# A change to a kernel

A Trainium2 kernel in Tile. Each change is traced through the code before it is run; then its result is given, and at the end why.

## The inputs

From the reference program:

~~~python
D_MODEL = 1024
BATCH = 1
SEQ = 256
DEPTH = 2
GRID_W = 64
CTX_LEN = 256
EPS = 1e-6
ROPE_THETA = 10000.0
A_HEADS = 4
A_DH = 64
A_W = A_HEADS * 2 * A_DH
Q_BLOCK = 128
B_GROUPS = 4
B_GW = 128
B_W = B_GROUPS * B_GW
POOL_WINDOWS = (2, 4, 8, 16)
C_HEADS = 8
C_DH = 64
C_W = C_HEADS * C_DH
NA_ROWS = 8
NA_COLS = 16
D_GROUPS = 4
D_GW = 128
D_W = D_GROUPS * D_GW
CHUNK = 128
N_BRANCH = 4
FFN_HIDDEN = ((8 * D_MODEL // 3 + 255) // 256) * 256
OFF_AQ = 0
OFF_AK = OFF_AQ + A_W
OFF_AV = OFF_AK + A_W
OFF_B = OFF_AV + A_W
OFF_CQ = OFF_B + B_W
OFF_CK = OFF_CQ + C_W
OFF_CV = OFF_CK + C_W
OFF_DU = OFF_CV + C_W
OFF_DV = OFF_DU + D_W
OFF_G = OFF_DV + D_W
IN_COLS = OFF_G + N_BRANCH * D_MODEL
BRANCH_WIDTHS = (A_W, B_W, C_W, D_W)
MIX_W = A_W + B_W + C_W + D_W
kernel_name = 'hybrid_gated_branch_diffusion_block'
_drawn_inputs = setup_inputs
def setup_inputs(seed: int = 0) -> dict:
    key = jax.random.key(seed)
    ks = jax.random.split(key, 24)
    f32 = jnp.float32
    D = D_MODEL
    L = DEPTH
    def nrm(k, shape, scale):
        return jax.random.normal(k, shape, f32) * scale
    return {
        'x': nrm(ks[0], (BATCH, SEQ, D), 1.0),
        'c': nrm(ks[1], (BATCH, D), 1.0),
        'ctx': nrm(ks[2], (BATCH, CTX_LEN, D), 1.0),
        'c_ctx': nrm(ks[3], (D,), 1.0),
        'w_mod': nrm(ks[4], (L, D, 6 * D), 0.5 * D ** -0.5),
        'b_mod': nrm(ks[5], (L, 6 * D), 0.02),
        'norm1_g': 1.0 + nrm(ks[6], (L, D), 0.02),
        'w_in': nrm(ks[7], (L, D, IN_COLS), D ** -0.5),
        'a_qk_g': 1.0 + nrm(ks[8], (L, 2, A_DH), 0.02),
        'a_lambda': nrm(ks[9], (L, 4, A_DH), 0.1),
        'a_subln_g': 1.0 + nrm(ks[10], (L, 2 * A_DH), 0.02),
        'b_pool_w': nrm(ks[11], (L, B_GROUPS, B_GW, B_GW), B_GW ** -0.5),
        'b_pool_s': 1.0 + nrm(ks[12], (L, B_W), 0.1),
        'c_qk_g': 1.0 + nrm(ks[13], (L, 2, C_DH), 0.02),
        'c_rpb': nrm(ks[14], (L, C_HEADS, 2 * NA_ROWS - 1, 2 * NA_COLS - 1), 0.5),
        'd_vn_g': 1.0 + nrm(ks[15], (L, D_W), 0.02),
        'd_ws': nrm(ks[16], (L, D_GROUPS, CHUNK, CHUNK), CHUNK ** -0.5),
        'd_bs': 1.0 + nrm(ks[17], (L, D_GROUPS, CHUNK), 0.02),
        'w_branch': nrm(ks[18], (L, MIX_W, D), A_W ** -0.5),
        'w_out': nrm(ks[19], (L, D, D), D ** -0.5),
        'norm2_g': 1.0 + nrm(ks[20], (L, D), 0.02),
        'w_gu': nrm(ks[21], (L, D, 2 * FFN_HIDDEN), D ** -0.5),
        'w_down': nrm(ks[22], (L, FFN_HIDDEN, D), FFN_HIDDEN ** -0.5),
    }
def setup_inputs(seed=0):
    import zlib
    import numpy as np
    out = dict(_drawn_inputs(seed))
    spreads = {}
    factors = {'norm1_g': 5.513,
     'a_qk_g': 8.0,
     'a_lambda': 8.0,
     'a_subln_g': 64.0,
     'b_pool_s': 2.809,
     'c_qk_g': 8.0,
     'c_rpb': 8.0,
     'd_vn_g': 8.0,
     'd_bs': 8.0,
     'norm2_g': 7.14}
    for name, (base, spread) in spreads.items():
        noise = np.random.default_rng([zlib.crc32(name.encode()), seed]).standard_normal(out[name].shape)
        drawn = base * np.exp(spread * noise) if base else spread * noise
        out[name] = __import__('jax').numpy.asarray(drawn.astype(out[name].dtype))
    for name, factor in factors.items():
        out[name] = (out[name] * factor).astype(out[name].dtype)
    return out
~~~

## The kernel

This version passes the check below. Parts that the changes do not touch are left out, as marked.

~~~python
import math
from contextlib import ExitStack
from itertools import islice
import numpy as np
import concourse.bass as bass
import concourse.tile as tile
from concourse import mybir
from concourse._compat import with_exitstack
F32 = mybir.dt.float32
F32R = mybir.dt.float32r
I32 = mybir.dt.int32
BF16 = mybir.dt.bfloat16
# ... lines 13 to 17 left out
P = 128
D = 1024
KD = D // P
SEQ = 256
CTX = 256
DEPTH = 2
GRID_W = 64
EPS = 1e-6
HID = 2816
NHT = HID // P
POOL_WINDOWS = (2, 4, 8, 16)
COL_A, COL_B, COL_C, COL_DU, COL_DV, COL_G = 0, 1536, 2048, 3584, 4096, 4608
OFF_AQ, OFF_AK, OFF_AV, OFF_CQ, OFF_CK, OFF_CV, OFF_DV = range(0, 7 * 512, 512)
OFF_B, OFF_DU, OFF_G = 0, 512, 1024
MASKED = -1.0e30
N_SLOT = 13
@with_exitstack
def hybrid_block(ctx: ExitStack, tc: tile.TileContext, t: dict, out: bass.AP):
# ... lines 36 to 38 left out
    wraw = ctx.enter_context(tc.tile_pool(name="wraw", bufs=4))
    wsp = ctx.enter_context(tc.tile_pool(name="wsp", bufs=3))
    slot = ctx.enter_context(tc.tile_pool(name="slot", bufs=N_SLOT))
    tmp = ctx.enter_context(tc.tile_pool(name="tmp", bufs=4))
    atp = ctx.enter_context(tc.tile_pool(name="atp", bufs=6))
    ptp = ctx.enter_context(tc.tile_pool(name="ptp", bufs=4))
    stk = ctx.enter_context(tc.tile_pool(name="stk", bufs=1))
# ... lines 46 to 57 left out
    def quad(name, shape):
        return ptp.tile(shape, F32, tag="q", name=name)
# ... lines 60 to 62 left out
        return atp.tile([P, 512], F32, tag="at", name=name)
    def new_slot(name, dt=F32):
        return slot.tile([P, 4, 512], dt, tag="S", name=name)
# ... lines 66 to 68 left out
    def new_pair(name, n_tok):
        if n_tok > SEQ:
            return new_slot(name + "_hi", F32R), new_slot(name + "_lo", F32R)
        both = slot.tile([P, 2, 4, SEQ], F32R, tag="S", name=name)
# ... lines 73 to 75 left out
    def weave(main, *fillers):
        owed = [0.0] * len(fillers)
        for _ in main:
            for n, (f, rate) in enumerate(fillers):
                owed[n] += rate
                while owed[n] >= 1.0:
                    owed[n] -= 1.0
                    if next(f, 0) is None:
                        continue
                    owed[n] = -1.0e9
    def drain(f):
        for _ in f:
            pass
    deferred = []
    def defer(f, wait):
        deferred.append([wait, f])
# ... lines 92 to 102 left out
    def lo_of(o, full, hi):
        return nc.vector.tensor_tensor(o, full, hi.bitcast(F32), op=ALU.subtract)
# ... lines 105 to 132 left out
        h = smb.tile([P, 32], F32, tag="nh", name="nr_h")[:, :n]
# ... lines 134 to 137 left out
        for _ in range(3):
# ... lines 139 to 150 left out
                wf = wraw.tile([P, 1024], F32, tag="wraw", name="w_mod")
# ... lines 152 to 165 left out
    def first_load(part):
        ws = []
        for k0 in range(0, KD, 4):
            w = slot.tile([P, 2, 4, 256], F32, tag="S", name="w_mod0")
            for v in range(2):
                nc.sync.dma_start(w[:, v], t["w_mod"][k0 // 4, 4 * v + part])
            ws.append(w)
        return ws
    def first_conditioning(part, ws):
        ps = aux("ps_mod")
        for k in range(KD):
            for v in range(2):
                j = 64 * v + 32 * (k % 2)
                mm(ps[j:j + 32, :256], csil[:, k, :], ws[k // 4][:, v, k % 4, :], k < 2, k >= KD - 2)
# ... lines 180 to 185 left out
        k0 = 2 * part
        for s in range(2):
            nc.vector.tensor_tensor(mcol[0][:, 0:2, s, k0:k0 + 2], view[:, s], bcol[0][:, 0:2, k0:k0 + 2], op=ALU.add)
    def gate_row(l, vec, s):
        g = quad("gate_row", [P, 2, 512])
        r = mscr[l, vec // 3, s * D:(s + 1) * D].rearrange("(o h n) -> o h n", o=1, h=2)
        nc.sync.dma_start(g, r.to_broadcast([P, 2, 512]))
        return g
    def split_weights(src, into=None):
        _, nk, nc_ = src.shape
        raw = wraw.tile([P, 1024], F32, tag="wraw", name="w_raw")
        rv = raw[:, :nk * nc_].rearrange("p (k n) -> p k n", k=nk)
        nc.sync.dma_start(rv, src)
        if into is None:
            hi = wsp.tile([P, 1024], F32R, tag="whi", name="w_hi")
            lo = wsp.tile([P, 1024], F32R, tag="wlo", name="w_lo")
            hv = hi[:, :nk * nc_].rearrange("p (k n) -> p k n", k=nk)
            lv = lo[:, :nk * nc_].rearrange("p (k n) -> p k n", k=nk)
        else:
            hv, lv = into
# ... lines 206 to 217 stand in the diff
            k0, hv, lv = held[order[n]]
            for i in group:
                for k in range(2):
                    ah, al = act(k0 + k, i)
                    mm(banks[i], ah, hv[:, k, :], n == 0 and k == 0, False)
                    mm(banks[i], ah, lv[:, k, :], False, False)
                    mm(banks[i], al, hv[:, k, :], False, n == n_k // 2 - 1 and k == 1)
                if n == n_k // 2 - 1:
                    consume(i, banks[i])
        up = list(range(n_k // 2))
        late = up[-2:] if pairs else []
        for n in up:
            into = kept() if first is not None and given is None and n < n_k // 2 - 2 else None
            hv, lv = split_weights(w[n, col // 512], into) if given is None else given[n]
            held.append((2 * n, hv, lv))
            flush(len(groups[0]) // 2)
            if n not in late:
                products(n, groups[0], up)
            yield
        for i in groups[0] if late else []:
            for n in late:
                products(n, [i], up)
            yield
        for group in groups[1:]:
            for n in up:
                flush(len(group) // 2)
                products(n, group, up[::-1] if not ahead else up)
                yield
    def by_token_wide(w, col, act, n_k, tiles, consume):
        banks = {i: bank(f"pw{i}") for i in tiles}
        for n in range(n_k // 2):
            c0 = col // 256
            raw = wraw.tile([P, 1024], F32, tag="wraw", name="w_raw")
            nc.sync.dma_start(raw.rearrange("p (c k n) -> p c k n", c=2, k=2),
                              w[n // 2, c0:c0 + 2, :, n % 2 * 2:n % 2 * 2 + 2].rearrange("c p k n -> p c k n"))
            hi = wsp.tile([P, 1024], F32R, tag="whi", name="w_hi")
            lo = wsp.tile([P, 1024], F32R, tag="wlo", name="w_lo")
            nc.scalar.copy(hi, raw)
            lo_of(lo, raw, hi)
            hv, lv = (x.rearrange("p (c k n) -> p c k n", c=2, k=2) for x in (hi, lo))
# ... lines 258 to 269 left out
    def split_pair(w, cols, n, kept=False, later=False):
# ... lines 271 to 274 left out
    def split_pair_now(w, cols, n, kept, later):
        raw = wraw.tile([P, 1024], F32, tag="wraw", name="w_raw")
# ... lines 277 to 279 left out
        if kept:
            both = slot.tile([P, 2, 1024], F32R, tag="S", name="keep")
            hi, lo = both[:, 0], both[:, 1]
        else:
            hi = wsp.tile([P, 1024], F32R, tag="whi", name="w_hi")
            lo = wsp.tile([P, 1024], F32R, tag="wlo", name="w_lo")
# ... lines 286 to 291 left out
    def by_token_pair(w, cols, act, n_k, tiles, consume, first=None, given=()):
        groups = [tiles] if first is None else [first, [i for i in tiles if i not in first]]
        banks = {i: bank(f"pg{i}") for i in tiles}
        held = []
        def products(n, group, begin, end):
            hv, lv = held[n]
            for i in group:
                o = banks[i].rearrange("p (c n) -> p c n", c=2)
                for k in range(2):
                    ah, al = act(2 * n + k, i)
                    mm(o, ah, hv[:, :, k, :], begin and k == 0, False)
                    mm(o, ah, lv[:, :, k, :], False, False)
                    latest[0] = mm(o, al, hv[:, :, k, :], False, end and k == 1).ins
                if end:
                    consume(i, banks[i])
        up = list(range(n_k // 2))
        for n in up:
            if n < len(given):
                held.append(given[n])
            else:
                held.append(split_pair(w, cols, n))
            flush(1)
            products(n, groups[0], n == 0, n == up[-1])
            yield
        for group in groups[1:]:
            for n in up:
                flush(1)
                products(n, group, n == 0, n == up[-1])
                yield
    def by_feature(w, col, act, n_k, n_tok, consume):
        ps = [bank(f"pf{j}")[:, :n_tok] for j in range(2)]
        for k0 in range(0, n_k, 4):
            hv, lv = split_weights(w[k0 // 4, col // 256])
            flush(2 if n_tok > SEQ else 1)
            for j in range(2):
                feature_products(ps[j], hv, lv, act, k0, n_k, j, 0, n_tok)
# ... lines 328 to 330 left out
    def feature_products(o, hv, lv, act, k0, n_k, j, a, b, begin=None, end=None):
        c = slice(j * P, (j + 1) * P)
        begin = k0 == 0 if begin is None else begin
        end = k0 + 4 == n_k if end is None else end
        for k in range(4):
            ah, al = act(k0 + k)
# ... lines 337 to 352 stand in the diff
                    feature_products(banks[n][j], hv, lv, act, k0, 8, j, SEQ, n_tok)
                yield
        for n, k0, hv, lv in held[::-1]:
            flush(2 if n_tok > SEQ else 1)
            for j in range(2):
                feature_products(banks[n][j], hv, lv, act, k0, 8, j, 0, SEQ, k0 == 4, k0 == 0)
            if n == 0 and k0 == 0:
                for m, (_, _, consume) in enumerate(cols):
                    for j in range(2):
                        consume(j, banks[m][j])
            yield
    def modulated(l, g_name, v_shift, v_scale, res):
        gcol = small("gcol", KD)
        nc.sync.dma_start(gcol, t[g_name][l])
        hs, ls = [], []
        n, ms, a = {}, {}, {}
        def squares(s, i, hf):
            if hf == 0:
                ms[s, i] = asmall("ms", 2)
# ... lines 372 to 383 stand in the diff
                ls.extend(new_slot(f"h_lo{i}", F32R) for i in range(2))
            if s not in a:
                a[s] = asmall("mod_a", KD)
            ka, kb = ks[0], ks[-1] + 1
            nc.vector.scalar_tensor_tensor(a[s][:, ka:kb], mcol[l][:, v_scale, s, ka:kb], 1.0, gcol[:, ka:kb], op0=ALU.add, op1=ALU.mult)
            for k0 in ks[::2]:
                pt = aux("ps_nT")
                for u in range(2):
                    for i in range(2):
                        nc.tensor.transpose(pt[:, u * 256 + i * P:u * 256 + (i + 1) * P], n[s, i][:, (k0 + u) * P:(k0 + u + 1) * P], ident)
                full = work("h_full")
                for u in range(2):
                    nc.scalar.activation(full[:, u * 256:(u + 1) * 256], pt[:, u * 256:(u + 1) * 256], AF.Identity,
                                         bias=mcol[l][:, v_shift, s, k0 + u:k0 + u + 1], scale=a[s][:, k0 + u:k0 + u + 1])
                fv = full.rearrange("p (u n) -> p u n", u=2)
                hd = hs[k0 // 4][:, k0 % 4:k0 % 4 + 2, s * 256:(s + 1) * 256]
                ld = ls[k0 // 4][:, k0 % 4:k0 % 4 + 2, s * 256:(s + 1) * 256]
                nc.scalar.copy(hd, fv)
                lo_of(ld, fv, hd)
        def put_tile(s, i, ks):
# ... lines 404 to 406 left out
            if s not in a:
                a[s] = asmall("mod_a", KD)
                nc.vector.scalar_tensor_tensor(a[s], mcol[l][:, v_scale, s], 1.0, gcol, op0=ALU.add, op1=ALU.mult)
            pts = [aux("ps_nT")[:, :2 * P] for _ in range(2)]
            full = work("h_full")
            t0 = s * 256 + i * P
            hd = hs[ks[0] // 4][:, :, t0:t0 + P]
            part = lambda u: (full[:, u * P:(u + 1) * P], pts[u // 2][:, u % 2 * P:(u % 2 + 1) * P],
                              a[s][:, ks[u]:ks[u] + 1], mcol[l][:, v_shift, s, ks[u]:ks[u] + 1])
            def turn():
                for u in range(4):
                    nc.tensor.transpose(part(u)[1], n[s, i][:, ks[u] * P:(ks[u] + 1) * P], ident)
# ... lines 419 to 423 left out
                for u in range(2, 4):
                    o, x, scale, shift = part(u)
                    nc.vector.scalar_tensor_tensor(o, x, scale, shift.to_broadcast([P, P]), op0=ALU.mult, op1=ALU.add)
            fv = full.rearrange("p (u n) -> p u n", u=4)
# ... lines 428 to 433 stand in the diff
    def moving_of(hs, ls, n_tok):
        return lambda k: (hs[k // 4][:, k % 4, :n_tok], ls[k // 4][:, k % 4, :n_tok])
    def qk_consumer(name, qk, op, row, which=None, wait=2, groups=((0, 1, 2, 3),)):
        ready = {}
        def consume(i, ps):
            group = [g for g in groups if i in g][0]
            n = awork("qn")
            nc.scalar.copy(n, ps)
            sq = work("sq")
            nc.scalar.activation(sq, ps, AF.Square, scale=0.125)
            if group not in ready:
                ready[group] = smb.tile([P, 32], F32, tag="ms", name="hms"), smb.tile([P, 32], F32, tag="rs", name="hrs"), []
            ms, rs_all, scales = ready[group]
            j = 8 * group.index(i)
            nc.vector.tensor_reduce(ms[:, j:j + 8], sq.rearrange("p (g d) -> p g d", g=8), axis=AX.X, op=ALU.add)
            rs = rs_all[:, j:j + 8]
            def scale():
                n3 = n.rearrange("p (g d) -> p g d", g=8)
                nc.vector.tensor_tensor(n3, n3, rs.unsqueeze(2).to_broadcast([P, 8, 64]), op=ALU.mult)
                if which is not None and i < 2:
                    cg, sg = op["rope", which]
                    w = work("qw")
                    for b in range(2):
                        sgb = sg[:, i, :].rearrange("p (a b e) -> p a b e", a=2, b=2)[:, :, b, :]
                        w4 = w.rearrange("p (g a b e) -> p g a b e", g=8, a=2, b=2)[:, :, :, b, :]
                        n4 = n.rearrange("p (g a b e) -> p g a b e", g=8, a=2, b=2)[:, :, :, 1 - b, :]
                        nc.vector.tensor_tensor(w4, n4, sgb.unsqueeze(1).to_broadcast([P, 8, 2, 16]), op=ALU.mult)
                    nc.vector.tensor_tensor(n3, n3, cg[:, i:i + 1, :].to_broadcast([P, 8, 64]), op=ALU.mult)
                    nc.vector.tensor_tensor(n, n, w, op=ALU.add)
                defer(flip, wait)
            def flip():
                if name not in qk:
                    qk[name] = new_slot(name)
                pt = aux("ps_qT")
                for f in range(4):
                    nc.tensor.transpose(pt[:, f * P:(f + 1) * P], n[:, f * P:(f + 1) * P], ident)
                o = qk[name][:, :, i * P:(i + 1) * P]
                if which is not None and i < 2:
                    nc.scalar.copy(o, pt.rearrange("p (f n) -> p f n", f=4))
                else:
                    nc.scalar.activation(o, pt.rearrange("p (f n) -> p f n", f=4), AF.Copy, scale=op["gqc"][:, row:row + 1])
            scales.append(scale)
            if len(scales) == len(group):
                rsqrt_rows(rs_all[:, :8 * len(group)], ms[:, :8 * len(group)])
                for f in scales:
                    defer(f, wait)
        return consume
# ... lines 481 to 486 left out
    def stacked(qT, kT, hp, n_q):
        qs = stk.tile([P, 2, 512], F32R, tag="qs", name="q_stack")[:, :, :n_q]
        ks = stk.tile([P, 2, 512], F32R, tag="ks", name="k_stack")
# ... lines 490 to 498 left out
    def score(o, parts, c, qt, k0, n_key):
        qs, ks, ql = parts
# ... lines 501 to 503 left out
    def diff_attention(qT, kT, v, tiles, y_hi, y_lo, nlam, gsub):
        nt = len(tiles)
        st = {}
        def keys(qt):
            return (0, 4) if qt < 2 else (2, 2)
        def scores(h, qt):
            k0, nk = keys(qt)
# ... lines 511 to 530 left out
        def flip(h, qt):
            nk = keys(qt)[1]
# ... lines 533 to 539 left out
        def values(h, qt):
            k0, nk = keys(qt)
# ... lines 542 to 549 left out
        def finish(h):
# ... lines 551 to 555 left out
            rs = asmall("u_rs", nt)
# ... lines 557 to 561 left out
        def put(h):
            u = st.pop(("y", h))
            pt = aux("ps_yT")[:, :nt * P]
            for qt in range(nt):
                nc.tensor.transpose(pt[:, qt * P:(qt + 1) * P], u[:, qt * P:(qt + 1) * P], ident)
            hd = y_hi[:, h, :nt * P]
            nc.scalar.activation(hd, pt, AF.Copy, scale=gsub)
            nc.vector.scalar_tensor_tensor(y_lo[:, h, :nt * P], pt, gsub, hd.bitcast(F32), op0=ALU.mult, op1=ALU.subtract)
# ... lines 570 to 572 left out
        end = (nt - 1)
# ... lines 574 to 588 left out
    def head_attention(l, qT, kT, v, tiles, y_hi, y_lo):
        st = {}
        def keys(qt):
            return (0, 4) if qt < 2 else (2, 2)
        def scores(h, qt):
            hp = h // 2
            k0, nk = keys(qt)
# ... lines 596 to 610 left out
        def flip(h, qt):
            nk = keys(qt)[1]
# ... lines 613 to 619 left out
        def values(hp, s):
            k0, nk = keys(2 * s)
            pts = [st.pop(("pT", 2 * hp + c, s)) for c in range(2)]
            po = aux("ps_co")[:, :256]
            for k in range(nk):
                for c in range(2):
                    h = 2 * hp + c
                    mm(po[64 * c:64 * c + 64, :], v[:, k0 + k, h * 64:(h + 1) * 64], pts[c][:, k, :], k == 0, k == nk - 1)
            hd = y_hi[:, hp, s * 256:s * 256 + 256]
            nc.scalar.copy(hd, po)
            lo_of(y_lo[:, hp, s * 256:s * 256 + 256], po, hd)
        def stack(hp):
            b = quad("bias", [P, 2, 6, 64])
# ... lines 633 to 635 left out
            st["bias"] = b
            st["parts"] = stacked(qT, kT, hp, len(tiles) * P)
        units = []
        for hp in range(4):
            units.append(("stack", hp))
            for s in range(len(tiles) // 2):
# ... lines 642 to 653 left out
    def load_res(src, name):
        r = slot.tile([P, 2, D], F32, tag="S", name=name)
        nc.sync.dma_start(r, src.rearrange("(i p) d -> p i d", p=P))
        return r
    xscr = dscr.tile([SEQ, D], F32, name="xscr")
    later = []
    def cond_steps():
        while later:
            yield from conditioning(*later[0])
# ... lines 663 to 668 stand in the diff
    for l in range(DEPTH):
        last = l == DEPTH - 1
        lam_init = 0.8 - 0.6 * math.exp(-0.3 * l)
        n_tok = SEQ if last else SEQ + CTX
        tiles = [0, 1] if last else [0, 1, 2, 3]
        streams = [0] if last else [0, 1]
        w_in, w_inf = t["w_in"][l], t["w_inf"][l]
        op = {}
        def small_operands():
# ... lines 678 to 691 left out
            turn = quad("turn", [P, 2, 2, 2, 64])
# ... lines 693 to 697 left out
        if l == 0:
            res = [load_res(t["x"], "res_x"), load_res(t["ctx"], "res_c")]
# ... lines 700 to 702 left out
            hs, ls, squares, norm, put = modulated(l, "norm1_g", 0, 1, res)
            for s in range(2):
                for i in range(2):
                    squares(s, i, 0)
                    squares(s, i, 1)
                    norm(s, i)
            def quarters():
                loaded = [first_load(0), first_load(1)]
                for part in range(4):
                    if part in (1, 2):
                        loaded.append(first_load(part + 1))
                    first_conditioning(part, loaded[part])
                    for s in range(2):
                        put(s, range(2 * part, 2 * part + 2))
# ... lines 717 to 719 left out
                        small_operands()
                    yield
            begin = quarters()
            next(begin)
        else:
# ... lines 725 to 731 stand in the diff
        def merge_by_token(n, br, yh, yl):
            if n == 0:
                acc.append(slot.tile([P, 2, D], F32, tag="S", name="acc"))
            if n == 3:
                for i in range(2):
                    h, lo = new_pair(f"ac{i}", n_tok)
                    ac_hi.append(h)
                    ac_lo.append(lo)
            for half_ in range(2):
                cols = slice(half_ * 512, half_ * 512 + 512)
# ... lines 742 to 745 left out
                yield from by_token_wide(w_inf, OFF_G + br * D + half_ * 512, st, KD, tiles, gate)
                def merge(i, ps):
                    a = acc[0][:, i, cols]
# ... lines 749 to 753 left out
                yield from by_token_wide(t["w_branch"][l, br:br + 1], half_ * 512,
                                         lambda k, i: (yh[:, k, i * P:(i + 1) * P], yl[:, k, i * P:(i + 1) * P]), 4, tiles, merge)
# ... lines 756 to 768 left out
        def merge_branch(n, br, yh, yl):
            if last:
# ... lines 771 to 774 left out
            if n == 3:
                for i in range(2):
                    h, lo = new_pair(f"ac{i}", n_tok)
                    ac_hi.append(h)
                    ac_lo.append(lo)
            for d0 in range(0, KD, 2):
# ... lines 781 to 784 left out
                yield from by_feature(w_inf, OFF_G + br * D + d0 * P, mv, KD, n_tok, gate)
# ... lines 786 to 797 left out
                yield from by_feature(t["w_branch"][l, br:br + 1], d0 * P,
                                      lambda k: (yh[:, k, :n_tok], yl[:, k, :n_tok]), 4, n_tok, merge)
        qk = {}
        wait = 2
        def mixing():
# ... lines 803 to 806 left out
            lpr = work("lpr")[:, :128].rearrange("p (a d) -> p a d", a=2)
            av4 = al.rearrange("p (a b) d -> p a b d", a=2)
            nc.vector.tensor_tensor(lpr, av4[:, :, 0, :], av4[:, :, 1, :], op=ALU.mult)
            nc.vector.tensor_reduce(lp, lpr, axis=AX.X, op=ALU.add)
            nc.scalar.activation(lp, lp, AF.Exp)
# ... lines 812 to 818 stand in the diff
                if n:
                    mixing()
                yield from part
        weave(a_proj(), (begin, 1.0 if l == 0 else 1.3))
        ya_hi, ya_lo = new_pair("ya", n_tok)
        def a_attn():
            while deferred:
                yield
            yield from diff_attention(qk["aq"], qk["ak"], qk["av"], tiles, ya_hi, ya_lo, op["nlam"], op["gsub"])
        def d_branch():
            vD = new_slot("vD")
            mix = quad("mix", [P, 2, 4, P])
# ... lines 831 to 833 left out
            def dv_consumer(i, ps):
# ... lines 835 to 837 left out
                rs = small("drs", 1)
                rsqrt_eps(rs, ms)
                nc.vector.tensor_scalar_mul(vD[:, i, :], ps, rs)
            yield from by_token(w_in, OFF_DV, st, KD, tiles, dv_consumer)
            yd_hi, yd_lo = new_pair("yd", n_tok)
            for g0 in (0, 2):
                uD = quad("uD", [P, 2, 512])
                yield from by_feature(w_inf, OFF_DU + g0 * P, mv, KD, n_tok,
                                      lambda j, ps: nc.scalar.copy(uD[:, j, :n_tok], ps))
                for g in (g0, g0 + 1):
                    ps = aux("ps_sv")[:, :n_tok]
                    for i in tiles:
                        mm(ps[:, i * P:(i + 1) * P], vD[:, i, g * P:(g + 1) * P], wst[:, g, :], True, True)
                    y = work("yd")[:, :n_tok]
                    nt = len(tiles)
# ... lines 853 to 855 left out
                    nc.scalar.copy(yd_hi[:, g, :n_tok], y)
# ... lines 857 to 863 left out
        def c_proj():
            yield from by_token(w_in, OFF_CQ, st, KD, tiles, qk_consumer("cq", qk, op, 4, None, wait, (tuple(tiles),)))
            yield from by_token(w_in, OFF_CK, st, KD, [0, 1, 2, 3], qk_consumer("ck", qk, op, 5, None, wait))
            yield from by_token(w_in, OFF_CV, st, KD, [0, 1, 2, 3], keep_consumer("cv", qk))
        weave(c_proj(), (f, 0.6 if last else 1.5))
        drain(f)
# ... lines 870 to 875 left out
        def b_products():
            yb.extend(new_pair("yb", n_tok))
            held = slot.tile([P, 4, SEQ + P], F32, tag="S", name="pool_c")
# ... lines 879 to 884 left out
                    bufs = slot.tile([P, 3, 2, SEQ + 16], F32, tag="S", name="pool")
# ... lines 886 to 903 left out
            def project(pair):
                yb_hi, yb_lo = yb[:2]
                both = aux("ps_pw") if ns == 1 else None
                for g in pair:
                    ps = aux("ps_pw") if ns > 1 else both[:, g % 2 * SEQ:g % 2 * SEQ + SEQ]
# ... lines 909 to 911 left out
            for g0 in (2, 0):
                cs = [window(g0), window(g0 + 1)]
                yield from by_feature(w_inf, OFF_B + g0 * P, mv, KD, n_tok, lambda j, ps: cs[j](j, ps))
            yb.append(project)
        def b_merge():
            for n, pair in enumerate(((2, 3), (0, 1))):
                defer(lambda pair=pair: yb[2](pair), n + 1)
            yield from merge_branch(2, 1, yb[0], yb[1])
        f = c_attn()
        if last:
            weave(b_products(), (f, 0.9))
            weave(merge_branch(1, 0, ya_hi, ya_lo), (f, 0.9))
            weave(b_merge(), (f, 0.9))
        else:
            weave(merge_branch(1, 0, ya_hi, ya_lo), (f, 2.0))
            drain(f)
            weave(b_products(), (cond, 0.85))
            weave(b_merge(), (cond, 0.85))
        drain(f)
        weave(merge_branch(3, 2, yc_hi, yc_lo), (cond, 0.85))
# ... lines 932 to 956 stand in the diff
                def consume(i, ps):
                    s, ii = i // 2, i % 2
                    y = work("rs_y")
                    nc.vector.tensor_tensor(y, ps, rows[s][:, nh, :], op=ALU.mult)
                    rr = res[s][:, ii, nh * 512:(nh + 1) * 512]
                    nc.vector.tensor_tensor(rr, rr, y, op=ALU.add)
                    if not final:
                        return
                    if nxt is None:
                        nc.sync.dma_start(out[i * P:(i + 1) * P, nh * 512:(nh + 1) * 512], rr)
                    else:
                        nxt[2](s, ii, nh)
                return consume
# ... lines 970 to 979 stand in the diff
                first_pairs.append(both)
                for _ in range(4):
                    next(products)
                low()
                norm(0, 0)
                for _ in range(3):
                    next(products)
                a, b = (put.tile(0, 0, range(k0, k0 + 4)) for k0 in (0, 4))
                a[0](), b[0]()
                a[1](), a[2](), a[3](), b[1](), b[2](), b[3](), a[4]()
                next(products)
                b[4]()
                norm(0, 1)
                first_pairs.append(split_pair(t["w_gu"][l], (0, NHT // 2), 3))
                drain(products)
                for _ in range(3):
                    next(g)
                a, b = (put.tile(0, 1, range(k0, k0 + 4)) for k0 in (0, 4))
                a[0](), b[0]()
                a[1](), a[2](), a[3](), b[1](), b[2](), a[4]()
                behind.extend([b[3]().ins, b[4]().ins])
                for _ in range(5):
                    next(g)
        if l == 0:
# ... lines 1004 to 1022 stand in the diff
                hid = []
                def act_h(k, i):
                    x = hid[k // 4]
                    return x[:, k % 4, 0, i * P:(i + 1) * P], x[:, k % 4, 1, i * P:(i + 1) * P]
                for h0 in range(p0, p1, 2):
                    if (h0 - p0) % 4 == 0:
                        hid.append(slot.tile([P, 4, 2, n_tok], F32R, tag="S", name="hid"))
                    prods = {}
                    def gated(i, ps):
                        sl = work("silu")[:, :256]
                        nc.scalar.activation(sl, ps[:, :256], AF.Silu)
                        if not prods:
                            prods["both"] = awork("prod")
                        p_ = prods["both"][:, i * 256:i * 256 + 256]
                        nc.vector.tensor_tensor(p_, sl, ps[:, 256:], op=ALU.mult)
                    def turn(prods=prods, x=hid[-1], j=(h0 - p0) % 4):
                        pt = aux("ps_hT")
                        pr = prods["both"]
# ... lines 1041 to 1044 left out
                        hd = x[:, j:j + 2, 0, :]
                        nc.scalar.copy(hd, pv)
                        lo_of(x[:, j:j + 2, 1, :], pv, hd)
                    yield from by_token_pair(t["w_gu"][l], (h0 // 2, NHT // 2 + h0 // 2), st2, KD, tiles, gated,
                                             [0] if h0 == 0 else None, first_pairs if h0 == 0 else ())
# ... lines 1050 to 1056 stand in the diff
                def act_h(k, i):
                    x = hid[k // per]
                    return x[:, k % per, 0, i * P:(i + 1) * P], x[:, k % per, 1, i * P:(i + 1) * P]
                for h0 in range(p0, p1, 2):
                    sl = {}
                    if (h0 - p0) % per == 0:
                        hid.append(slot.tile([P, per, 2, n_tok], F32R, tag="S", name="hid"))
                    def act(j, ps):
                        sl[j] = work("silu")[:, :n_tok]
                        nc.scalar.activation(sl[j], ps, AF.Silu)
                    def prod(j, ps):
                        h = h0 - p0 + j
                        nc.vector.tensor_tensor(sl[j], sl[j], ps, op=ALU.mult)
                        hd = hid[h // per][:, h % per, 0, :]
                        nc.scalar.copy(hd, sl[j])
# ... lines 1072 to 1105 stand in the diff
    nf = 16
    inv = (f(10000.0) ** (-np.arange(nf, dtype=f) / f(nf))).astype(f)
    ar = (tok // GRID_W).astype(f)[:, None] * inv
    ac = (tok % GRID_W).astype(f)[:, None] * inv
    ang = np.concatenate([ar, ar, ac, ac], axis=-1).astype(f)
# ... lines 1111 to 1115 left out
    col = np.arange(GRID_W)
    w0 = np.clip(col - 8, 0, GRID_W - 16)
    ok = (col[None, :] >= w0[:, None]) & (col[None, :] < w0[:, None] + 16)
# ... lines 1119 to 1125 left out
def _laid_out(i):
    a = {k: np.asarray(v) for k, v in i.items()}
    f = np.float32
    col8 = lambda v: v.reshape(DEPTH, KD, P).transpose(0, 2, 1)
    col4 = lambda v: v.reshape(DEPTH, 4, P).transpose(0, 2, 1)
    cc = np.stack([a["c"][0], a["c_ctx"]], axis=-1).reshape(KD, P, 2).transpose(1, 0, 2)
    swap = lambda v: v.reshape(DEPTH, 2, 2, 16)[:, :, ::-1].reshape(DEPTH, 64)
    aqk, cqk = a["a_qk_g"], a["c_qk_g"]
    qk = np.stack([aqk[:, 0], swap(aqk[:, 0]), aqk[:, 1], swap(aqk[:, 1]), cqk[:, 0], cqk[:, 1]], axis=1)
    col = np.arange(GRID_W)
    dc = np.clip(col[None, :] - col[:, None] + 15, 0, 30)
# ... lines 1137 to 1139 left out
    def pieces(w, nk, nc_):
        m, k, n = w.shape
        return w.reshape(m, k // (nk * P), nk, P, n // nc_, nc_).transpose(0, 1, 4, 3, 2, 5)
    by_token = lambda w: pieces(w, 2, 512)
    by_feature = lambda w: pieces(w, 4, 256)
    w_in = a["w_in"]
# ... lines 1146 to 1170 left out
~~~

## The check

Each version is built for the chip and then run in the instruction-level simulator with its race detector on. The run must end, and the outputs must be finite and agree with the reference within bounds. A version can fail by a data race, a semaphore race, a deadlock, NaN or inf, wrong values, a read of memory that it has not written, or a refusal by the build. The simulator fills memory that was never written with NaN and refuses most reads of bytes that still belong to an earlier tile. Tile gives a tile its slot at its first write; tiles of one tag take their slots in the order in which the code first writes them, while other ready work may be reordered; a deadlock over slots is found when the kernel is built.

## Change 1, to the kernel above

~~~diff
--- before.py
+++ after.py
@@ -206,12 +206,21 @@
         nc.scalar.copy(hv, rv)
         lo_of(lv, rv, hv)
         return hv, lv
+    def split_steps(src, into=None):
+        _, nk, nc_ = src.shape
+        raw = wraw.tile([P, 1024], F32, tag="wraw", name="w_raw")
+        rv = raw.rearrange("p (k n) -> p k n", k=nk)
+        nc.sync.dma_start(rv, src)
+        if into is None:
+            into = wsp.tile([P, 1024], F32R, tag="whi", name="w_hi"), wsp.tile([P, 1024], F32R, tag="wlo", name="w_lo")
+        hv, lv = (x.rearrange("p (k n) -> p k n", k=nk) for x in into)
+        return (hv, lv), lambda: nc.scalar.copy(hv, rv), lambda: lo_of(lv, rv, hv)
     behind = []
     def kept():
         both = slot.tile([P, 2, 2, 512], F32R, tag="S", name="keep")
         return both[:, 0], both[:, 1]
     def by_token(w, col, act, n_k, tiles, consume, first=None, ahead=False, pairs=False, given=None):
-        groups = [tiles] if first is None else [first, [i for i in tiles if i not in first]]
+        groups = [tiles] if first is None else first if isinstance(first[0], list) else [first, [i for i in tiles if i not in first]]
         banks = {i: bank(f"pt{i}") for i in tiles}
         held = []
         def products(n, group, order):
@@ -337,16 +346,12 @@
             mm(o[:, a:b], hv[:, k, c], ah[:, a:b], begin and k == 0, False)
             mm(o[:, a:b], hv[:, k, c], al[:, a:b], False, False)
             mm(o[:, a:b], lv[:, k, c], ah[:, a:b], False, end and k == 3)
-    def by_feature_pair(cols, act, n_tok):
+    def by_feature_pair(cols, act, n_tok, given):
         banks = [[bank(f"pf{j}")[:, :n_tok] for j in range(2)] for _ in cols]
         held = []
         for n, (w, col, _) in enumerate(cols):
             for k0 in (0, 4):
-                into = None
-                if n == 0:
-                    kept = slot.tile([P, 2, 4, 256], F32R, tag="S", name="keep")
-                    into = kept[:, 0], kept[:, 1]
-                hv, lv = split_weights(w[k0 // 4, col // 256], into)
+                hv, lv = given[len(held)]
                 held.append((n, k0, hv, lv))
                 flush(2 if n_tok > SEQ else 1)
                 for j in range(2):
@@ -372,12 +377,16 @@
             c = slice(hf * 512, hf * 512 + 512)
             nc.scalar.activation(work("n_sq"), res[s][:, i, c], AF.Square, scale=1.0 / math.sqrt(D), accum_out=ms[s, i][:, hf:hf + 1])
         def norm(s, i):
+            norm_of(s, i)()
+        def norm_of(s, i):
             m = ms[s, i]
             rs = asmall("rs", 1)
             nc.vector.scalar_tensor_tensor(rs, m[:, 0:1], EPS, m[:, 1:2], op0=ALU.add, op1=ALU.add)
             nc.gpsimd.tensor_tensor(rs, rs, half[:, :1], op=ALU.pow)
-            n[s, i] = quad("n_tok", [P, D])
-            nc.vector.tensor_scalar_mul(n[s, i], res[s][:, i, :], rs)
+            def norm_apply():
+                n[s, i] = quad("n_tok", [P, D])
+                nc.vector.tensor_scalar_mul(n[s, i], res[s][:, i, :], rs)
+            return norm_apply
         def put(s, ks):
             if not hs:
                 hs.extend(new_slot(f"h_hi{i}", F32R) for i in range(2))
@@ -428,6 +437,7 @@
             return (turn, scalar_half, vector_half, lambda: nc.scalar.copy(hd, fv),
                     lambda: lo_of(ls[ks[0] // 4][:, :, t0:t0 + P], fv, hd))
         put.tile = put_tile
+        norm.of = norm_of
         return hs, ls, squares, norm, put
     def stationary_of(hs, ls):
         return lambda k, i: (hs[k // 4][:, k % 4, i * P:(i + 1) * P], ls[k // 4][:, k % 4, i * P:(i + 1) * P])
@@ -663,6 +673,7 @@
             done.add(later.pop(0))
     cond = cond_steps()
     done = set()
+    ak_done, ak_products = [], []
     def need(l, gi):
         while (l, gi) not in done:
             next(cond)
@@ -725,7 +736,7 @@
             small_operands()
             hs, ls = begin_next
             nc.sync.dma_start(xscr.rearrange("(i p) d -> p i d", p=P), res[0])
-            begin = put_x
+            begin = iter(())
         st = stationary_of(hs, ls)
         mv = moving_of(hs, ls, n_tok)
         acc, ac_hi, ac_lo = [], [], []
@@ -812,7 +823,12 @@
             nc.vector.tensor_tensor(nlam, lp[:, 1:2], lp[:, 0:1], op=ALU.subtract)
             nc.vector.tensor_scalar(nlam, nlam, 1.0, -lam_init, op0=ALU.mult, op1=ALU.add)
         def a_proj():
-            yield from by_token(w_in, OFF_AK, st, KD, [0, 1, 2, 3], qk_consumer("ak", qk, op, 2, 1, wait, ((2, 3), (0, 1)) if last else ((0, 1, 2, 3),)), None if l == 0 else [2, 3], True)
+            keys_done = qk_consumer("ak", qk, op, 2, 1, wait, ((2, 3), (0, 1)) if last else ((0, 1, 2, 3),))
+            if last:
+                ak_done.append(keys_done)
+                yield from ak_products[0]
+            else:
+                yield from by_token(w_in, OFF_AK, st, KD, [0, 1, 2, 3], keys_done)
             queries = by_token(w_in, OFF_AQ, st, KD, tiles, qk_consumer("aq", qk, op, 0, 0, wait, (tuple(tiles),)))
             values = by_token(w_in, OFF_AV, st, KD, [0, 1, 2, 3], keep_consumer("av", qk))
             for n, part in enumerate((values, queries) if last else (queries, values)):
@@ -932,25 +948,60 @@
         res = [load_res(t["x"] if l == 0 else xscr, "res_x")]
         if not last:
             res.append(load_res(t["ctx"], "res_c"))
-        def boundary(nxt):
-            _, _, squares, norm, put = nxt
-            def ctx_steps():
-                for _ in range(3):
-                    yield
-                for i in range(2):
-                    norm(1, i)
-                for k0 in range(0, KD, 2):
-                    yield
-                    put(1, range(k0, k0 + 2))
-                yield
-            def x_steps():
-                for i in range(2):
-                    norm(0, i)
-                yield
-                for k0 in range(0, KD, 2):
-                    put(0, range(k0, k0 + 2))
-                    yield
-            return ctx_steps(), x_steps()
+        def stream_by_stream(products, nxt, g, srcs, given):
+            norm, put = nxt[3].of, nxt[4].tile
+            ks = range(0, 4), range(4, 8)
+            def split(n):
+                both, hi, lo = split_steps(srcs[n], split_slot() if n == 0 else None)
+                given.append(both)
+                return hi, lo
+            def split_slot():
+                both = slot.tile([P, 2, 1024], F32R, tag="S", name="keep")
+                return both[:, 0], both[:, 1]
+            with tc.manual_schedule(engines={mybir.EngineType.PE, mybir.EngineType.DVE, mybir.EngineType.Activation}):
+                hi0, lo0 = split(0)
+                hi0()
+                for _ in range(4):
+                    next(products)
+                lo0()
+                hi1, lo1 = split(1)
+                hi1()
+                norm(1, 0)()
+                for _ in range(4):
+                    next(products)
+                lo1()
+                apply = norm(1, 1)
+                a, b = (put(1, 0, k) for k in ks)
+                a[0](), b[0]()
+                a[1](), a[3](), b[1](), b[3]()
+                a[2](), apply(), a[4](), b[2](), b[4]()
+                for _ in range(4):
+                    next(products)
+                a, b = (put(1, 1, k) for k in ks)
+                a[0](), b[0]()
+                apply = norm(0, 0)
+                a[1](), a[3](), b[1](), b[3]()
+                a[2](), apply(), a[4](), b[2]()
+                for _ in range(2):
+                    next(products)
+                hi2, lo2 = split(2)
+                hi2()
+                hi3, lo3 = split(3)
+                for _ in range(2):
+                    next(products)
+                b[4](), lo2()
+                apply = norm(0, 1)
+                a, b = (put(0, 0, k) for k in ks)
+                a[0](), b[0]()
+                next(g)
+                a[1](), a[3](), hi3(), b[1](), b[3]()
+                a[2](), apply(), lo3(), a[4](), b[2](), b[4]()
+                next(g)
+                a, b = (put(0, 1, k) for k in ks)
+                a[0](), b[0]()
+                a[1](), b[1](), a[3](), b[3]()
+                a[2](), b[2](), a[4](), b[4]()
+                next(g)
         def residual(vec, nxt):
             rows = {s: gate_row(l, vec, s) for s in streams}
             def consumer(nh, final):
@@ -970,10 +1021,9 @@
             return consumer
         if l == 0:
             need(0, 1)
-        by_stream = None if last else [2, 3]
+        by_stream = [[2], [3], [0], [1]]
         nxt = modulated(l, "norm2_g", 3, 4, res)
         cons = residual(2, nxt)
-        ctx_steps, x_steps = boundary(nxt)
         def tile_by_tile(products, g, first_pairs, norm, put):
             with tc.manual_schedule(engines={mybir.EngineType.PE, mybir.EngineType.DVE, mybir.EngineType.Activation}):
                 both, low = split_pair(t["w_gu"][l], (0, NHT // 2), 2, True, True)
@@ -1004,19 +1054,15 @@
             need(0, 2)
         act_o = stationary_of(ac_hi, ac_lo)
         weave(by_token(t["w_out"][l], 0, act_o, KD, tiles, cons(0, True)))
+        last_parts = [split_weights(t["w_out"][l, n, 1], kept() if n < 2 else None) for n in range(4)]
+        last_products = by_token(t["w_out"][l], 512, act_o, KD, tiles, cons(1, True), [0] if last else by_stream, given=last_parts)
         if last:
-            last_parts = [split_weights(t["w_out"][l, n, 1], kept() if n < 2 else None) for n in range(4)]
-            last_products = by_token(t["w_out"][l], 512, act_o, KD, tiles, cons(1, True), [0], given=last_parts)
             first_pairs = [split_pair(t["w_gu"][l], (0, NHT // 2), n, True) for n in range(2)]
-            norm_put = nxt[3:]
-        else:
-            weave(by_token(t["w_out"][l], 512, act_o, KD, tiles, cons(1, True), by_stream), (ctx_steps, 1.0))
-            drain(ctx_steps)
+        norm2 = nxt
         hs2, ls2 = nxt[:2]
         mv2 = moving_of(hs2, ls2, n_tok)
         nxt = None if last else modulated(l + 1, "norm1_g", 0, 1, res)
         cons = residual(5, nxt)
-        ctx_next, x_next = boundary(nxt) if not last else (None, None)
         def swiglu_by_token(first_pairs):
             st2 = stationary_of(hs2, ls2)
             for p0, p1 in ((0, 14), (14, NHT)):
@@ -1050,7 +1096,7 @@
                     defer(lambda turn=turn: in_order(latest[0], turn), 2)
                 for nh in range(2):
                     yield from by_token(t["w_down"][l, p0 // 2:p1 // 2], nh * 512, act_h, p1 - p0, tiles, cons(nh, p1 == NHT))
-        def swiglu():
+        def swiglu(given, ends):
             for p0, p1 in ((0, 14), (14, NHT)):
                 per = 2 if n_tok > SEQ else 4
                 hid = []
@@ -1072,34 +1118,33 @@
                         lo_of(hid[h // per][:, h % per, 1, :], sl[j], hd)
                     cols = [(t["w_gu"][l], h0 * P, act), (t["w_gu"][l], HID + h0 * P, prod)]
                     if h0 == 0 and not last:
-                        yield from by_feature_pair(cols, mv2, n_tok)
+                        yield from by_feature_pair(cols, mv2, n_tok, given)
                     else:
                         for w, col, consume in cols:
                             yield from by_feature(w, col, mv2, KD, n_tok, consume)
                 for nh in range(2):
                     end = p1 == NHT
-                    if end and nh and not last:
-                        need(1, 0)
-                        at_end[0] = True
-                    yield from by_token(t["w_down"][l, p0 // 2:p1 // 2], nh * 512, act_h, p1 - p0, tiles,
-                                        cons(nh, end), by_stream if nh and end else None)
-        at_end = [False]
-        def ctx_late():
-            while not at_end[0]:
-                yield
-            yield from ctx_next
+                    if end and nh:
+                        parts = [split_weights(t["w_down"][l, p0 // 2 + n, 1], kept() if n < 2 else None) for n in range(4)]
+                        ends.append(by_token(t["w_down"][l, p0 // 2:p1 // 2], 512, act_h, p1 - p0, tiles, cons(1, True), by_stream, given=parts))
+                        return
+                    yield from by_token(t["w_down"][l, p0 // 2:p1 // 2], nh * 512, act_h, p1 - p0, tiles, cons(nh, end))
         if last:
             g = swiglu_by_token(first_pairs)
-            tile_by_tile(last_products, g, first_pairs, *norm_put)
+            tile_by_tile(last_products, g, first_pairs, *norm2[3:])
             drain(g)
         else:
-            late = ctx_late()
-            g = swiglu()
-            weave(islice(g, 8), (x_steps, 1.5))
-            weave(g, (cond, 0.85), (late, 1.0))
-            drain(late)
+            given, ends = [], []
+            g = swiglu(given, ends)
+            w_gu = t["w_gu"][l]
+            stream_by_stream(last_products, norm2, g, [w_gu[k, c] for c in (0, NHT // 2) for k in (0, 1)], given)
+            weave(g, (cond, 0.85))
+            need(1, 0)
             drain(cond)
-            begin_next, put_x = nxt[:2], x_next
+            parts, w_next = [], t["w_in"][l + 1]
+            ak_products.append(by_token(w_next, OFF_AK, stationary_of(*nxt[:2]), KD, [0, 1, 2, 3], lambda i, ps: ak_done[0](i, ps), [2, 3], True, given=parts))
+            stream_by_stream(ends[0], nxt, ak_products[0], [w_next[n, OFF_AK // 512] for n in range(4)], parts)
+            begin_next = nxt[:2]
 def _shape_constants():
     f = np.float32
     tok = np.arange(SEQ)
~~~

### Trace

1. The hunks in the diff's order.
- `split_steps` adds a split whose copy and subtract are returned as callables (tags wraw, whi, wlo).
- `by_token` accepts a list of groups.
- `by_feature_pair` takes its weights from `given`.
- `norm` is divided into `norm_of` and `norm_apply` (tag q), and `norm.of` is attached.
- Two lists, `ak_done` and `ak_products`, are added. Layer 1's `begin` becomes `iter(())`.
- `a_proj` resumes a stored generator in the last layer.
- `boundary` is replaced by `stream_by_stream`, a manual schedule of PE, DVE and Activation. It uses `put.tile`, tag S, the wsp tags, aux banks and `work("h_full")`.
- `by_stream` becomes `[[2], [3], [0], [1]]`. The second w_out half and the last w_down half receive preloaded parts.
- `swiglu` takes `given` and `ends`, and the tail calls `stream_by_stream` twice.

2. `by_token` with four groups and `given`: `up` is 0..3 and `late` is empty, so each group yields 4 times and there are 16 yields. `stream_by_stream` calls `next(products)` 4+4+4+2+2 = 16 times. Tile 2 is consumed at the 4th, tile 3 at the 8th, tile 0 at the 12th and tile 1 at the 16th. `norm(1, 0)` follows the 4th, `norm(1, 1)` the 8th, `norm(0, 0)` the 12th and `norm(0, 1)` the 16th. Every norm therefore comes after its tile's sums, and this count closes.

3. Do slots of tag S run out at layer 0's first boundary? `res` takes 2, `ac_hi` and `ac_lo` take 4 (n_tok 512), `kept()` for n<2 takes 2, the new h pairs take 4, and `split_slot` takes 1. The total is 13 and `N_SLOT = 13`. At the second boundary, `res` takes 2, `hid` takes 8/2 = 4, kept takes 2, h takes 4 and `split_slot` takes 1, again 13. The old `hs2` has had its last reader by then. Both fit.

4. Do the whi and wlo tags (3 buffers) block? w_out parts 2 and 3 hold two, and `split(1)` takes the third. Later groups walk `up[::-1]`, so the last group reads parts 3 and 2 in its first two steps. Those are the 13th and 14th `next`. `hi2()` is written after the 14th, when a buffer is free, and `hi3()` comes later still. No cycle shows here.

5. Are the weights matched with the products? `given` is ordered (column 0, k 0), (0, 1), (11, 0), (11, 1). `by_feature_pair` walks n, k0 as (0,0), (0,4), (1,0), (1,4), with `HID // 256 = 11 = NHT // 2`. All four are appended before the first `next(g)`. For w_down, `p0 // 2 + n` gives 7..10 at column piece 1, the same pieces as the slice `7:11`. These agree.

6. Is `ak_done[0]` read before it exists? The keys' first group is consumed at its 4th yield. Only three `next(g)` calls run inside `stream_by_stream`, and `a_proj` appends `keys_done` before resuming. `stationary_of(*nxt[:2])` holds the list objects that are extended later. This closes.

7. Next, the order of the `put.tile` callables. The returned tuple is `(turn, scalar_half, vector_half, lambda: nc.scalar.copy(hd, fv), lambda: lo_of(...))`. So index 1 fills the first half of `full`, index 2 fills the second, index 3 copies all of `fv` into `hd`, and index 4 subtracts. The printed vector loop is `for u in range(2, 4)`, which writes `full[:, 256:512]`. `fv` is `full.rearrange("p (u n) -> p u n", u=4)`, all 512 columns.

8. The kept `tile_by_tile` calls `a[1](), a[2](), a[3]()`, so both halves are written before the copy. The new code for put(1, 0) is `a[1](), a[3](), b[1](), b[3]()` and, on the next line, `a[2](), apply(), a[4](), b[2](), b[4]()`. Hence `a[3]()` is emitted while only columns 0..255 of this `h_full` tile can have been written.

9. Could something else have written columns 256..511? `full = work("h_full")` is a new tile for each `put_tile` call. `turn` writes only PSUM (`part(u)[1]`). The body of `scalar_half` is not printed, but the vector loop covering u = 2 and 3 and the name of the other callable leave it u = 0 and 1. No other line names this tile.

10. Could grouping by engine make Activation wait for DVE? Tile builds dependencies from accesses as instructions are traced. `a[2]()` comes after `a[3]()`, so the tracker sees a read of `full[:, 256:512]` followed by a write: the DVE write waits for the copy, never the reverse. A manual schedule keeps engine order and does not reverse that relation. The Trainium skill's overview calls the engines independent processors joined only through semaphores, so no hardware effect supplies the missing wait.

11. Trip by trip: the first put, (1, 0), copies `ks` 2 and 3 of each half-slot from unwritten columns. The same happens at put (1, 1), at put (0, 0) with `a[1](), a[3](), hi3(), b[1](), b[3]()`, and at put (0, 1), where `a[3](), b[3]()` again precede `a[2](), b[2]()`. The second boundary repeats all four. Each copy reads bytes that are either fresh or still belong to an earlier tile of the tmp pool.

12. Remaining places. Each pair of puts needs four aux tiles, as in `tile_by_tile`; the pool's size is not printed. The q tag holds `gate_row` for two streams plus `n_tok` tiles. The first put's `n[1, 0]` has its last reader in `a[0](), b[0]()`, before the third normalised tile is written. With 4 buffers this fits.

13. Forecast: slot counts, weight order and generator counts hold. The reversed copy is certain on every schedule and is met at the first put of layer 0's first boundary. A wrong value downstream would come only after that read, so the unwritten read of `h_full` is the first expected failure.

Verdict before the run: it reads memory that it has not written, or goes out of bounds (chance of passing: 4 in 100).

### Result

The version deadlocked.

~~~text
DeadlockException: Deadlock detected!
Tile n_tok_5327 (needed by I-5328, InstTensorScalarPtr from kernel.py::388) is waiting for a slot of tag 'q' of pool 'ptp' (bufs=4); all of that tag's slots are held by gate_row_5099, gate_row_5101, gate_row_5275, gate_row_5277.
Tile w_mod_5712 (needed by I-5713, InstDMACopy from kernel.py::152) is waiting for a slot of tag 'wraw' of pool 'wraw' (bufs=4); all of that tag's slots are held by w_mod_5682, w_raw_5319, w_raw_5467, w_raw_5472.
If the tiles on a line above must be live at the same time, raise bufs= for their tag or give some of them another tag.
  line 1213, in kernel: build(nc, arrays)
  line 1206, in build: with tile.TileContext(nc) as tc:
~~~

## Trying a fix

Tag q has 4 buffers. The message's first line has the tile from `norm_apply` (`n_tok_5327`) waiting while four `gate_row` tiles hold them: two from `residual(2, nxt)`, two from `residual(5, nxt)`. The change leaves `last_products` unrun until `stream_by_stream`, so vector 2's rows are still needed by later groups, yet vector 5's rows are already written. DVE order puts `norm(1, 0)()` before those groups' consumers: a cycle. Its second line, four wraw tiles, is likely a consequence, as `lo1()` sits behind that norm. Step 12 counted one pair. Layer 0 must load vector 5's rows after `stream_by_stream`; its three `next(g)` never use `cons`. Steps 8 and 11 also hold: all four puts copy `h_full` before `vector_half`, so `a[2]` and `b[2]` must precede `a[3]` and `b[3]`.

~~~diff
--- before.py
+++ after.py
@@ -974,6 +974,6 @@
                 a, b = (put(1, 0, k) for k in ks)
                 a[0](), b[0]()
-                a[1](), a[3](), b[1](), b[3]()
-                a[2](), apply(), a[4](), b[2](), b[4]()
+                a[1](), a[2](), a[3](), apply(), a[4]()
+                b[1](), b[2](), b[3](), b[4]()
                 for _ in range(4):
                     next(products)
@@ -981,6 +981,6 @@
                 a[0](), b[0]()
                 apply = norm(0, 0)
-                a[1](), a[3](), b[1](), b[3]()
-                a[2](), apply(), a[4](), b[2]()
+                a[1](), a[2](), a[3](), apply(), a[4]()
+                b[1](), b[2](), b[3]()
                 for _ in range(2):
                     next(products)
@@ -995,11 +995,11 @@
                 a[0](), b[0]()
                 next(g)
-                a[1](), a[3](), hi3(), b[1](), b[3]()
-                a[2](), apply(), lo3(), a[4](), b[2](), b[4]()
+                a[1](), a[2](), a[3](), apply(), hi3(), lo3(), a[4]()
+                b[1](), b[2](), b[3](), b[4]()
                 next(g)
                 a, b = (put(0, 1, k) for k in ks)
                 a[0](), b[0]()
-                a[1](), b[1](), a[3](), b[3]()
-                a[2](), b[2](), a[4](), b[4]()
+                a[1](), a[2](), b[1](), b[2]()
+                a[3](), b[3](), a[4](), b[4]()
                 next(g)
         def residual(vec, nxt):
@@ -1063,5 +1063,6 @@
         mv2 = moving_of(hs2, ls2, n_tok)
         nxt = None if last else modulated(l + 1, "norm1_g", 0, 1, res)
-        cons = residual(5, nxt)
+        if last:
+            cons = residual(5, nxt)
         def swiglu_by_token(first_pairs):
             st2 = stationary_of(hs2, ls2)
@@ -1139,4 +1140,5 @@
             w_gu = t["w_gu"][l]
             stream_by_stream(last_products, norm2, g, [w_gu[k, c] for c in (0, NHT // 2) for k in (0, 1)], given)
+            cons = residual(5, nxt)
             weave(g, (cond, 0.85))
             need(1, 0)
~~~

With two rows live, q holds two normalised tiles beside them; each later one takes a slot whose last readers stand earlier in the engine orders. Vector 5's rows come after the norms. The reordered calls keep each engine's own sequence and put every half of `h_full` before its copy. Tag S is full at 13 in both boundaries, and the sizes of aux, bank and small pools are not printed, so a second deadlock is the main risk. Chance of passing: 77 in 100.

The patched version passed the check.

The run confirms that the patch clears the deadlock and that the results agree; the patched version was not run on a chip. It cures the fault: vector 5's rows are loaded once vector 2's have had their last reader. It gives up only their early load beside layer 0's first boundary. The `h_full` hunks rest on the left-out `scalar_half` filling only the first half, and neither part ran alone. The printed code shows no further place.

## Why change 1 failed

The rule that decides, from the stated slot rule and the message: a slot is held until its tile's last access, here a read, and a first write must wait for a free one. The version before the change finished the second w_out half in `weave` before calling `residual(5, nxt)`, so two pairs of rows were never live together. The last layer has one stream, so it holds 1 + 1 rows and two `n_tok`.

On a chip. The build stops while the instructions are being ordered, so no program exists and nothing reaches a chip.

The trace in hindsight. Step 12 failed: "The q tag holds `gate_row` for two streams plus `n_tok` tiles. ... With 4 buffers this fits." It never listed the live `q` tiles one by one, as step 3 did for tag S, and so saw a single `residual` call.

Step 13 inherits the error: it says slot counts hold, and it puts a simulator read ahead of a deadlock found in the build.

Steps 7, 8, 9 and 11 describe another fault, in which `a[3]()` copies all of `fv` before `a[2]()` writes its second half. That reading fits the printed code, but no run showed it, since the build stopped first. The patched version writes each second half before its copy.

To carry over. When a change postpones a generator that still holds a consumer's tiles, count every tile of that tag live at the next first write, including those that later setup calls load early. Compare the sum with `bufs` before ranking any fault that only a run can show. A sum above `bufs` makes the first write wait; it deadlocks when the last readers of all the holding tiles must themselves come after that write.
